# A change to a kernel

A Trainium2 kernel in raw Bass. Each change is traced through the code before it is run; then its result is given, and at the end why.

## The inputs

From the reference program:

~~~python
D_MODEL = 1024
BATCH = 1
SEQ = 256
DEPTH = 2
HALF = D_MODEL // 2
HGRN_HEADS = 4
HGRN_DIM = HALF // HGRN_HEADS
HGRN_CHUNK = 64
FOX_HEADS = 8
FOX_DIM = HALF // FOX_HEADS
LRU_WIDTH = HALF
LRU_BLOCKS = 8
LRU_BLOCK_DIM = LRU_WIDTH // LRU_BLOCKS
LRU_C = 8.0
CONV_WIDTH = 4
SB_HEADS = 8
SB_DIM = HALF // SB_HEADS
Q_BLOCK = 128
D_FF = -(-8 * D_MODEL // (3 * 256)) * 256
N_EVEN = (DEPTH + 1) // 2
N_ODD = DEPTH // 2
ALPHA = (2 * DEPTH) ** 0.25
BETA = (8 * DEPTH) ** -0.25
EVEN_IN = 7 * HALF + FOX_HEADS
ODD_IN = 2 * LRU_WIDTH + 3 * HALF
EPS = 1e-5
N_EVEN_2 = (DEPTH + 1) // 2
N_ODD_2 = DEPTH // 2
EPS_2 = 1e-6
NEG = -1e30
TINY = 1e-30
D_FF_2 = 2816
NUM_BUCKETS = 32
MAX_DISTANCE = 2048
N_BIAS_COLS = 16
MLA_HEADS = 8
MLA_Q_RANK = 256
MLA_KV_RANK = 128
MLA_NOPE = 64
MLA_ROPE = 32
MLA_V = 64
MLA_QK_DIM = MLA_NOPE + MLA_ROPE
ROPE_THETA = 10000.0
DIL_PATTERNS = ((128, 1), (512, 4), (2048, 16))
DIL_HEADS_PER_GROUP = 4
DIL_HEAD_DIM = 64
DIL_BIAS_COL0 = 0
def setup_inputs(seed=0):
    out = dict(first_inputs(seed))
    for name, value in second_inputs(seed + 1).items():
        if name != "x":
            out[name + "_2"] = value
    return out
def setup_inputs(seed=0):
    import zlib
    import numpy as np
    out = dict(_drawn_inputs(seed))
    spreads = {}
    factors = {'ev_fox_bf': 64.0,
     'hgrn_lb': 5.408,
     'ev_hgrn_norm_g': 8.0,
     'od_conv_b': 3.952,
     'od_gate_a_b': 8.0,
     'od_gate_x_b': 8.0,
     'mla_q_a_norm_2': 7.171,
     'mla_kv_a_norm_2': 4.145,
     'mla_q_norm_2': 6.943,
     'mla_k_norm_2': 7.062,
     'dil_q_norm_2': 8.0,
     'dil_k_norm_2': 8.0,
     'swa_q_norm_2': 8.0,
     'swa_k_norm_2': 8.0,
     'swa_sinks_2': 200.0,
     'nsa_q_norm_2': 8.0,
     'nsa_k_norm_2': 8.0,
     'nsa_cmp_pos_2': 3.539,
     'ffn2_norm_2': 3.333}
    for name, (base, spread) in spreads.items():
        noise = np.random.default_rng([zlib.crc32(name.encode()), seed]).standard_normal(out[name].shape)
        drawn = base * np.exp(spread * noise) if base else spread * noise
        out[name] = __import__('jax').numpy.asarray(drawn.astype(out[name].dtype))
    for name, factor in factors.items():
        out[name] = (out[name] * factor).astype(out[name].dtype)
    return out
~~~

## The kernel

This version passes the check below. Parts that the changes do not touch are left out, as marked.

~~~python
from contextlib import ExitStack
from dataclasses import dataclass
import numpy as np
import concourse.bass as bass
from concourse import mybir
F32 = mybir.dt.float32
F32R = mybir.dt.float32r
ALU = mybir.AluOpType
ACT = mybir.ActivationFunctionType
AX = mybir.AxisListType
P = 128
S = 256
TT = S // P
D = 1024
KD = D // P
# ... lines 16 to 19 left out
ALPHA = 4 ** 0.25
# ... lines 21 to 25 left out
WARM = 0
SLOT = 4096
BANK = 512
# ... lines 29 to 38 left out
class Mark:
    def __init__(self, nc, name):
        self.sem = nc.alloc_semaphore(name)
        self.at = 0
    def after(self, n):
        return self.sem, self.at + n
    def passed(self, n):
        self.at += n
# ... lines 47 to 56 left out
        self.sem = nc.alloc_semaphore(name)
        self.n = 0
    def done(self, eng, ins):
        self.n += 1
        ins.then_inc(self.sem, 1)
        eng.wait_ge(self.sem, self.n)
# ... lines 63 to 67 left out
class Core:
    def __init__(self, nc, w, out):
        self.nc, self.w, self.out = nc, w, out
        sb = nc.alloc_sbuf_tensor
        self.ident = sb("ident", [P, P], F32)
# ... lines 73 to 75 left out
        self.x = sb("residual", [P, TT, D], F32)
        self.xn = sb("normed", [P, TT, D], F32)
        self.act_both = sb("act_both", [P, KD, 2, S], F32R)
        self.act_hi, self.act_lo = self.act_both[:, :, 0, :], self.act_both[:, :, 1, :]
        self.layer = sb("layer", [P, LAYER], F32)
# ... lines 81 to 84 left out
        self.spare = sb("gains_and_squares", [P, 3, D], F32)
        self.gb, self.scratch = self.spare[:, 0:2, :], self.spare[:, 2, :]
        self.r_rows = sb("rrms_rows", [P, S], F32)
        self.cols = sb("param_cols", [P, P], F32)
        self.cols2 = sb("param_cols2", [P, P], F32)
        self.st = sb("stats", [P, 64], F32)
        self.small = sb("small_tables", [P, w["const_small"].shape[1]], F32)
        self.bias_dram = nc.dram_tensor("bias_rows_dram", (28, 3 * P), F32).ap()
        self.ps = nc.alloc_psum_tensor("banks", [P, 8, BANK], F32)
        self.diag = sb("diag_rrms", [P, TT, P], F32)
        self.eps = sb("eps", [P, 2], F32)
# ... lines 96 to 101 left out
        self.summed = Mark(nc, "summed")
        self.mean_ready = Mark(nc, "mean_ready")
        self.split_ready = Mark(nc, "split_ready")
# ... lines 105 to 109 left out
        self.hidden_hi = Mark(nc, "hidden_hi")
        self.hidden_split = Mark(nc, "hidden_split")
        self.cross_copied = Mark(nc, "cross_copied")
        self.gate_up_summed = Mark(nc, "gate_up_summed")
# ... lines 114 to 119 stand in the diff
        self.product_copied = Mark(nc, "product_copied")
        self.scores_ready = Mark(nc, "scores_ready")
        self.logits_ready = Mark(nc, "logits_ready")
        self.probs_ready = Mark(nc, "probs_ready")
# ... lines 124 to 128 left out
        self.root_ready = Mark(nc, "root_ready")
        self.normed_ready = Mark(nc, "normed_ready")
        self.flipped = Mark(nc, "flipped")
        self.flip_copied = Mark(nc, "flip_copied")
# ... lines 133 to 149 left out
        self.dve = Steps(nc, "dve_steps")
# ... lines 151 to 156 left out
    def slot_view(self, j, k, n, at=0):
# ... lines 158 to 198 left out
        for layer in range(2):
# ... lines 200 to 220 left out
    def layer_views(self, *shapes):
        views, at = [], 0
# ... lines 223 to 232 left out
    def split_hi(self, act, until):
        for n in range(self.next_hi, until):
# ... lines 235 to 239 left out
            act.activation(self.hi(n), part.raw, ACT.Copy).then_inc(self.part_hi, 1)
        self.next_hi = max(self.next_hi, until)
    def split_lo(self, dve, until):
        for n in range(self.next_lo, until):
            part = self.parts[n]
            dve.wait_ge(self.part_hi, n + 1)
            dve.tensor_tensor(self.lo(n), part.raw, self.hi(n).bitcast(F32), ALU.subtract).then_inc(self.part_split, 1)
            if part.closes:
                dve.wait_ge(self.part_split, n + 1)
                dve.sem_inc(self.weights_used, 1)
        self.next_lo = max(self.next_lo, until)
# ... lines 251 to 264 left out
PARAM_AT = {}
# ... lines 266 to 270 left out
HEAD_GAINS = ["dil_q_norm_2", "dil_k_norm_2", "swa_q_norm_2", "swa_k_norm_2", "nsa_q_norm_2",
              "nsa_k0", "nsa_k1", "nsa_k2"]
GAIN_AT = {name: i for i, name in enumerate(HEAD_GAINS)}
LN_AT = {"ln_g": len(HEAD_GAINS), "ln_b": len(HEAD_GAINS) + 4 * KD}
# ... lines 275 to 284 left out
def begin(k):
    nc, w, ps = k.nc, k.w, k.ps
    with nc.Block() as block:
# ... lines 288 to 293 left out
        def _(act):
            for q in range(0, KD, 2):
                act.wait_ge(*k.flipped.after(q // 2 + 1))
                act.activation(k.act_hi[:, q:q + 2], ps[:, 4 + q // 2, :], ACT.Copy).then_inc(k.flip_copied.sem, 1)
# ... lines 298 to 307 left out
        def _(pe):
            pe.wait_ge(*k.consts_ready.after(1))
            pe.wait_ge(*k.x_loaded.after(16 * TT))
            for q in range(KD):
# ... lines 312 to 314 left out
                if q % 2:
                    ins.then_inc(k.flipped.sem, 1)
        @block.vector
        def _(dve):
            dve.memset(k.eps[:, 0:1], EPS_LN)
            dve.memset(k.eps[:, 1:2], EPS_RMS)
            for q in range(0, KD, 2):
                dve.wait_ge(*k.flip_copied.after(q // 2 + 1))
# ... lines 323 to 336 left out
    for name, row in LN_AT.items():
# ... lines 338 to 342 left out
def parameters(k, rows, rows2, table, rel, bias, n_loads):
    with k.nc.Block() as block:
        @block.tensor
        def _(pe):
            pe.wait_ge(*k.params_loaded.after(16 * n_loads))
            pe.transpose(k.ps[:, 0, 0:N_ROWS], rows[0:N_ROWS, :], k.ident[0:N_ROWS, 0:N_ROWS])
            pe.transpose(k.ps[:, 1, 0:N_ROWS2], rows2[0:N_ROWS2, :], k.ident[0:N_ROWS2, 0:N_ROWS2])
# ... lines 350 to 352 left out
        def _(dve):
            dve.wait_ge(*k.pe_a.after(1))
            dve.tensor_copy(bias[:], k.ps[0:BIAS_HEADS, 2, 0:3 * P]).then_inc(k.dve_a.sem, 1)
            dve.tensor_copy(k.cols[:, 0:N_ROWS], k.ps[:, 0, 0:N_ROWS])
            dve.tensor_copy(k.cols2[:, 0:N_ROWS2], k.ps[:, 1, 0:N_ROWS2])
        @block.sync
        def _(sp):
            sp.wait_ge(*k.dve_a.after(1))
            sp.dma_start(k.bias_dram, bias[:]).then_inc(k.bias_stored.sem, 16)
    k.params_loaded.passed(16 * n_loads)
    k.pe_a.passed(1)
    k.dve_a.passed(1)
# ... lines 365 to 439 stand in the diff
            if rows:
                dve.tensor_scalar(half_r, r, 0.5, None, ALU.mult)
                for t in range(TT):
                    ins = dve.tensor_scalar(k.diag[:, t], k.ident[:], r[:, t:t + 1], None, ALU.mult)
                ins.then_inc(k.rows_ready.sem, 1)
    @block.scalar
# ... lines 446 to 508 stand in the diff
        for t in (1, 0):
            acc = k.ps[:, 2 * t:2 * t + 2, :].rearrange("p b n -> p (b n)")
            dve.wait_ge(*k.acc[t])
            dve.scalar_tensor_tensor(out=k.x[:, t], in0=acc, scalar=scale[:, t:t + 1], in1=k.x[:, t],
                                     op0=ALU.mult, op1=ALU.add).then_inc(k.normed_ready.sem, 1)
    @block.sync
    def _(sp):
        for t in (1, 0):
            sp.wait_ge(*k.normed_ready.after(2 - t))
            sp.dma_start(k.out[0, P * t:P * t + P, :], k.x[:, t]).then_inc(k.stored.sem, 16)
        sp.wait_ge(*k.stored.after(16 * TT))
    k.normed_ready.passed(TT)
# ... lines 521 to 525 left out
def product(k, block, name, kt, pieces, enter=None, ahead=2, then="sqrt_and_others", loads=(), scaled=False):
    ps = k.ps
    first, n0 = k.first[name], k.part0[name]
    per = kt // 2
    n1 = n0 + per * len(pieces)
# ... lines 531 to 536 stand in the diff
    def bank(i, n):
        return 2 * (i % 2) + n
    @block.scalar
    def _(act):
        def copy_results(i):
            kind, dst, width = pieces[i]
            for n in range(done[i + 1] - done[i]):
                if n == 0:
                    act.wait_ge(k.part_used, n0 + per * (i + 1))
                if kind == "token":
                    if scaled and n == 0 and i == 0:
                        act.wait_ge(*k.r_ready)
                    act.activation(dst(n), ps[:, bank(i, n), 0:width], ACT.Copy,
                                   scale=k.r[:, n:n + 1] if scaled else 1.0).then_inc(k.product_copied.sem, 1)
                else:
                    rows, tiles = min(P, width), -(-min(S, width) // P)
                    act.activation(dst(n), ps[0:rows, bank(i, n), 0:S * tiles].rearrange("p (m s) -> p m s", m=tiles),
                                   ACT.Copy).then_inc(k.product_copied.sem, 1)
        for i in range(len(pieces)):
            k.split_hi(act, n0 + per * (i + 1))
            if i:
                copy_results(i - 1)
        k.split_hi(act, n1 + ahead)
        copy_results(len(pieces) - 1)
        if then:
# ... lines 562 to 567 stand in the diff
        def multiply(i, g, e, kind, width, t=None):
            n, q = n0 + per * i + g, 2 * g + e
            wh, wl = k.hi(n), k.lo(n)
            start, stop = q == 0, q == kt - 1
            if kind == "feature":
                for m in range(-(-width // P)):
                    c = slice(P * m, min(P * m + P, width))
                    out = ps[0:min(P, width - P * m), bank(i, m // 2), S * (m % 2):S * (m % 2) + S]
                    ins = split_products(pe, out, (wh[:, e, c], wl[:, e, c]),
                                         (k.act_hi[:, q, :], k.act_lo[:, q, :]), start and m % 2 == 0, stop,
                                         skip_group_check=True)
                return ins
            c = slice(P * t, P * t + P)
            out = ps[:, 2 * t + i if kind == "acc" else bank(i, t), 0:width]
            return split_products(pe, out, (k.act_hi[:, q, c], k.act_lo[:, q, c]), (wh[:, e, :], wl[:, e, :]),
                                  start, stop)
        for i, (kind, dst, width) in enumerate(pieces):
            if i >= 2 and done[i - 1]:
                pe.wait_ge(*k.product_copied.after(done[i - 1]))
            for g in range(per):
                n = n0 + per * i + g
# ... lines 589 to 595 left out
                for e in range(2):
                    if i == 0 and ready:
                        pe.wait_ge(*ready[2 * g + e])
                    for t in range(1 if kind == "feature" else TT):
                        ins = multiply(i, g, e, kind, width, t)
                ins.then_inc(k.part_used, 1)
    @block.sync
    def _(sp):
        for dst, src in loads:
# ... lines 605 to 616 stand in the diff
    first, n0 = k.first[name], k.part0[name]
    n1 = n0 + 2 * FT
    BODY = 4
# ... lines 620 to 627 stand in the diff
        def sb(part, shape, dt):
            return ctx.enter_context(nc.sbuf_tensor(f"{name}_{part}", shape, dt))
        silu, hid = sb("silu", [P, 2, S], F32), sb("hidden", [P, 2, S], F32)
        cross, total = (k.xn[:, i, :].rearrange("p (f u s) -> p f u s", f=2, u=2) for i in range(2))
        hid_hi, hid_lo = (sb(n, [P, 2, S], F32R) for n in ("hidden_hi", "hidden_lo"))
        dn_hi, dn_lo = (sb(n, [P, 2, 2, BANK], F32R) for n in ("down_hi", "down_lo"))
# ... lines 634 to 636 left out
        def at(eng, mark, f, turn):
            eng.wait_ge(mark.sem, turn * BODY + (mark.at + f + 1))
# ... lines 639 to 641 left out
        def part(f, u):
            return n0 + 2 * f + u
# ... lines 644 to 646 left out
        def _(pe):
            def products(f, u, q):
                bank = ps[:, 4 + 2 * (f % 2) + u, :]
# ... lines 650 to 673 left out
            for q in range(KD):
                pe.wait_ge(*ready[q])
# ... lines 676 to 697 left out
        FIRST = 2
        turns = (FT - FIRST - BODY) // BODY
        LAST = FIRST + BODY * turns
# ... lines 701 to 709 left out
        def _(act):
            def gate_up_hi(f, turn):
                if f % 2 == 0:
                    arrived(act, f, 0, turn)
                for u in range(2):
                    act.activation(k.hi(part(f, u)), k.parts[part(f, u)].raw, ACT.Copy).then_inc(k.part_hi, 1)
            def down_hi(f, turn):
# ... lines 717 to 720 left out
                act.activation(dn_hi[:, f % 2], raw_down(f), ACT.Copy).then_inc(k.down_hi.sem, 1)
            def step(f, turn):
                bank = 4 + 2 * (f % 2)
# ... lines 724 to 726 left out
                act.activation(cross[:, f % 2], ps[:, bank:bank + 2, S:2 * S], ACT.Copy).then_inc(k.cross_copied.sem, 1)
# ... lines 728 to 734 left out
                act.activation(hid_hi[:, f % 2, :], hid[:, f % 2, :], ACT.Copy).then_inc(k.hidden_hi.sem, 1)
# ... lines 736 to 750 left out
        def _(dve):
            def gate_up_lo(f, turn):
                for u in range(2):
                    at_part(dve, k.part_hi, f, u, turn)
                    n = part(f, u)
                    dve.tensor_tensor(k.lo(n), k.parts[n].raw, k.hi(n).bitcast(F32),
                                      ALU.subtract).then_inc(k.part_split, 1)
            def down_lo(f, turn):
                at(dve, k.down_hi, f, turn)
                dve.tensor_tensor(dn_lo[:, f % 2], raw_down(f), dn_hi[:, f % 2].bitcast(F32),
                                  ALU.subtract).then_inc(k.down_split.sem, 1)
                if f % 2:
                    at(dve, k.down_split, f, turn)
                    dve.sem_inc(k.weights_used, 2)
            def step(f, turn):
                bank = 4 + 2 * (f % 2)
                gate = total[:, f % 2, 0, :]
                at(dve, k.cross_copied, f, turn)
                if f >= 2:
                    at(dve, k.hidden_ready, f - 2, turn)
                if scaled:
                    k_gate = dve.tensor_tensor(gate, ps[:, bank, 0:S], cross[:, f % 2, 0, :], ALU.add)
                    k_gate.then_inc(k.gate_summed.sem, 1)
                    at(dve, k.gate_summed, f, turn)
                    dve.tensor_tensor(gate, gate, k.r_rows[:], ALU.mult).then_inc(k.gate_up_summed.sem, 1)
                    dve.tensor_tensor(total[:, f % 2, 1, :], ps[:, bank + 1, 0:S], cross[:, f % 2, 1, :],
                                      ALU.add).then_inc(k.up_summed.sem, 1)
                    at(dve, k.up_summed, f, turn)
                else:
                    dve.tensor_tensor(total[:, f % 2], ps[:, bank:bank + 2, 0:S], cross[:, f % 2],
                                      ALU.add).then_inc(k.gate_up_summed.sem, 1)
                    at(dve, k.gate_up_summed, f, turn)
                at(dve, k.silu_ready, f, turn)
                if f >= 2:
                    at(dve, k.hidden_split, f - 2, turn)
                dve.tensor_tensor(hid[:, f % 2, :], total[:, f % 2, 1, :], silu[:, f % 2, :],
                                  ALU.mult).then_inc(k.hidden_ready.sem, 1)
# ... lines 788 to 793 stand in the diff
                    gate_up_lo(f + 2, turn)
                else:
                    k.split_lo(dve, n1 + min(ahead, 3, 2 * (f + 3 - FT)))
                if f + 1 < FT - 1:
                    down_lo(f + 1, turn)
            k.split_lo(dve, n0 + RING)
            down_lo(0, 0)
            if scaled:
                dve.wait_ge(*k.pe_c.after(1))
# ... lines 803 to 808 stand in the diff
            def pair(c, turn):
                for down in range(2):
                    j = first + 2 * c + down
                    sp.wait_ge(k.weights_used, turn * 4 + (j - SLOTS + 1))
                    for dst, src in k.items[j]:
                        step = turn * (512 * D if down else 512)
                        sp.dma_start(dst, bass.AP(src.tensor, src.offset + step, src.ap))\
                          .then_inc(k.weights_in[j % SLOTS], 16)
            turns = (pairs - 3) // 2
            with sp.Fori(0, turns) as turn:
                for c in (2, 3):
# ... lines 820 to 825 stand in the diff
    for mark in (k.down_hi, k.down_split, k.hidden_hi, k.hidden_split, k.cross_copied, k.gate_up_summed, k.silu_ready,
                 k.hidden_ready):
        mark.passed(FT)
    if scaled:
# ... lines 830 to 833 left out
def softmax_attention(k, softmaxes, first_tile, base=None, fill=(0, 0, 0)):
    nc, ps = k.nc, k.ps
    M, G = len(softmaxes), len(softmaxes[0]["units"])
    DEPTH, DIAGS, FLIPS = max(6, 3 * G), 3, 6
    LAG = 2
# ... lines 839 to 845 left out
    with ExitStack() as ctx:
        def sb(name, shape):
            return ctx.enter_context(nc.sbuf_tensor(f"att{k.uid()}_{name}", shape, F32))
# ... lines 849 to 854 left out
        block = ctx.enter_context(nc.Block())
        @block.tensor
        def _(pe):
            def scores(m):
                for u, x in enumerate(softmaxes[m]["units"]):
                    n = m * G + u
                    bank = ps[:, n % 4, :]
# ... lines 862 to 881 left out
            def values(m):
                h = heads[m]
                pair = h // 2
                new_head = m == 0 or heads[m - 1] != h
                whole = ps[:, 6 + pair % 2, :]
                if new_head and h % 2 == 0:
                    if pair >= 2:
                        pe.wait_ge(*k.heads_done.after(pair - 1))
# ... lines 890 to 911 left out
        def _(dve):
# ... lines 913 to 953 left out
            def lower_part(pair):
                dve.wait_ge(*k.act_b.after(pair + 1))
                tile = first_tile + pair
                dve.tensor_tensor(k.act_lo[:, tile], ps[:, 6 + pair % 2, 0:S], k.act_hi[:, tile].bitcast(F32),
                                  ALU.subtract).then_inc(k.heads_done.sem, 1)
# ... lines 959 to 976 left out
        def _(act):
            def exponentials(m):
# ... lines 979 to 983 left out
                for u in range(G):
# ... lines 985 to 987 left out
                    for t in range(TT):
                        a, b = blocks[t]
                        ins = act.activation(probs[:, n % DEPTH, a:b], logits[:, n % DEPTH, a:b], ACT.Exp,
                                             bias=top[:, t:t + 1], scale=-1.0, accum_out=rows[:, m, t, u:u + 1])
                    ins.then_inc(k.probs_ready.sem, 1)
            for i in range(M + LAG + 1):
                if i < M:
                    exponentials(i)
                pair = last_of_pair(i - LAG - 1) if i > LAG else None
# ... lines 997 to 1007 left out
def transpose_mix(k, tiles):
    ps = k.ps
    with k.nc.Block() as block:
        @block.tensor
        def _(pe):
            for n, q in enumerate(tiles):
                for t in range(TT):
                    ins = pe.transpose(ps[:, n % 8, P * t:P * t + P], k.xn[:, t, P * q:P * q + P], k.ident[:])
                ins.then_inc(k.flipped.sem, 1)
        @block.scalar
        def _(act):
            for n, q in enumerate(tiles):
                act.wait_ge(*k.flipped.after(n + 1))
                act.activation(k.act_hi[:, q], ps[:, n % 8, 0:S], ACT.Copy).then_inc(k.act_a.sem, 1)
# ... lines 1022 to 1033 left out
def hgrn(k, q, z, v, g, key):
    nc, ps, w = k.nc, k.ps, k.w
    H = HGRN_HEADS
    with ExitStack() as ctx:
        def sb(name, shape):
            return ctx.enter_context(nc.sbuf_tensor(f"hgrn_{name}", shape, F32))
        masks = k.xn[:, 0, :].rearrange("p (l n) -> p l n", n=P)
        B = k.xn[:, 1, :].rearrange("p (h s) -> p h s", h=H)
# ... lines 1042 to 1047 left out
        ssq, rms = sb("ssq", [P, TT * H]), sb("rms", [P, TT * H])
        row = k.cols[:, PARAM_AT["hgrn_lb"]:PARAM_AT["hgrn_lb"] + 12]
# ... lines 1050 to 1096 left out
        with nc.Block() as block:
            @block.vector
            def _(dve):
                flat = B.rearrange("p h s -> p (h s)")
# ... lines 1101 to 1215 left out
    k.act.done(act, act.activation(a, a, ACT.Exp, scale=-1.0))
    return act.activation(a, a, ACT.Ln, bias=1.0)
def fox(k, q, key, v, f):
    nc = k.nc
    H = 8
    with ExitStack() as ctx:
        def sb(name, shape):
            return ctx.enter_context(nc.sbuf_tensor(f"fox_{name}", shape, F32))
# ... lines 1224 to 1259 left out
        stage, block = new_stage(k)
# ... lines 1261 to 1267 left out
def rg_lru(k, xr, gr, meanwhile):
    nc, ps, w = k.nc, k.ps, k.w
    with ExitStack() as ctx:
        def sb(name, shape):
            return ctx.enter_context(nc.sbuf_tensor(f"lru_{name}", shape, F32))
# ... lines 1273 to 1281 left out
        with nc.Block() as block:
# ... lines 1283 to 1291 left out
            def _(act):
                act.preload_act_table_set("natural_log_exp_and_others")
                log_sigmoid_parts(k, act, None, None, lam, sl[:], 0).then_inc(k.act_a.sem, 1)
                for n in range(2 * NH):
                    t, which = n // 2, n % 2
                    act.wait_ge(*k.pe_a.after(n + 1))
                    act.activation((ig if which else r)[:, t, :], ps[:, n, 0:S], ACT.Sigmoid,
                                   bias=(col["od_gate_x_b"] if which else col["od_gate_a_b"])[:, t:t + 1])\
# ... lines 1300 to 1302 left out
                for t in range(NH):
                    act.activation(a[:, t, :], r[:, t, :], ACT.Exp, scale=sp8[:, t:t + 1]).then_inc(k.act_b.sem, 1)
# ... lines 1305 to 1308 left out
                act.activation(g3[:], g3[:], ACT.Tanh, scale=0.7978845608028654).then_inc(k.act_b.sem, 1)
                act.wait_ge(*k.dve_b.after(3))
                act.activation(u[:], u[:], ACT.Sqrt).then_inc(k.act_b.sem, 1)
                act.wait_ge(*k.dve_b.after(4))
                act.activation(k.act_hi[:, 0:NH, :], g3[:], ACT.Copy).then_inc(k.act_b.sem, 1)
# ... lines 1314 to 1327 left out
            def _(dve):
# ... lines 1329 to 1339 left out
                dve.sem_inc(k.dve_a.sem, 1)
# ... lines 1341 to 1344 left out
                dve.sem_inc(k.dve_b.sem, 1)
# ... lines 1346 to 1354 left out
                dve.sem_inc(k.dve_b.sem, 1)
# ... lines 1356 to 1392 left out
def stick_breaking(k, q, key, v, minus, shut, tri):
    nc, ps = k.nc, k.ps
    H = 8
    W = 3 * P
    with ExitStack() as ctx:
        def sb(name, shape):
            return ctx.enter_context(nc.sbuf_tensor(f"stick_{name}", shape, F32))
        la, lom, lw, wt = (sb(n, [P, 2, W]) for n in ("la", "lom", "lw", "wt"))
        with nc.Block() as block:
# ... lines 1402 to 1438 left out
            def _(act):
# ... lines 1440 to 1451 left out
                for i in range(H + 2):
# ... lines 1453 to 1456 left out
                    if i >= 3 and i % 2:
                        pair = (i - 3) // 2
                        act.wait_ge(*k.heads_ready.after(2 * pair + 2))
# ... lines 1460 to 1462 left out
            def _(dve):
# ... lines 1464 to 1477 left out
                def finish(pair):
                    dve.wait_ge(*k.act_b.after(pair + 1))
                    dve.tensor_tensor(k.act_lo[:, NH + pair], ps[:, 6 + pair % 2, 0:S],
                                      k.act_hi[:, NH + pair].bitcast(F32), ALU.subtract).then_inc(k.heads_done.sem, 1)
# ... lines 1482 to 1492 left out
def odd_layer(k, stage, block, enter):
    with ExitStack() as ctx:
        def sb(name, shape):
            return ctx.enter_context(k.nc.sbuf_tensor(f"od_{name}", shape, F32))
# ... lines 1497 to 1499 left out
        product(k, block, "od_in", KD, [feature(xr), feature(gr), feature(qd), feature(kd),
                                        ("token", lambda t: vd[:, t, :], HALF)], enter)
# ... lines 1502 to 1509 left out
def first_block(k):
    sb = k.nc.sbuf_tensor
    with ExitStack() as ctx:
        rows, rows2 = (ctx.enter_context(sb(n, [P, P], F32)) for n in ("param_rows", "param_rows2"))
        table, rel, bias = (ctx.enter_context(sb(n, shape, F32)) for n, shape in (
            ("bias_table", [32 + MASK_SETS, 3 * P]), ("bias_rel", [32 + MASK_SETS, BIAS_HEADS]),
            ("bias_rows", [BIAS_HEADS, 3 * P])))
        loads = param_loads(k, rows, rows2, table, rel)
# ... lines 1518 to 1528 stand in the diff
MASK_SETS = 5
BIAS_HEADS = 12 + 8 + 8
def bias_tables():
    n = np.maximum(DELTA, 0)
    nf = np.maximum(n, 1).astype(np.float32)
# ... lines 1534 to 1566 left out
def mla(k, z):
    nc, ps, w = k.nc, k.ps, k.w
    H, QK = MLA_H, MLA_QK
    with ExitStack() as ctx:
        def sb(name, shape):
            return ctx.enter_context(nc.sbuf_tensor(f"mla_{name}", shape, F32))
        qT, kT = sb("qT", [QK, H, S]), sb("kT", [QK, H, S])
        kv = sb("kv", [P, TT, H, P])
        with ExitStack() as inner:
            def sbi(name, shape):
                return inner.enter_context(nc.sbuf_tensor(f"mla_{name}", shape, F32))
# ... lines 1578 to 1582 left out
            gains = sbi("gains", [P, 2, QK])
# ... lines 1584 to 1586 left out
            with nc.Block() as block:
                @block.sync
                def _(sp):
                    sp.dma_start(gains[:, 0], w["mla_q_norm_2"].to_broadcast([P, QK])).then_inc(k.loaded.sem, 16)
                    sp.dma_start(gains[:, 1], w["mla_k_norm_2"].to_broadcast([P, QK])).then_inc(k.loaded.sem, 16)
                @block.scalar
                def _(act):
                    for t in range(TT):
                        for i, (a, b) in enumerate(lat):
                            act.activation(cn[:, t, a:b], z[:, t, a:b], ACT.Square,
                                           scale=(b - a) ** -0.5, accum_out=ss[:, 2 * t + i:2 * t + i + 1])\
                               .then_inc(k.act_a.sem, 1)
                    act.wait_ge(*k.dve_a.after(1))
                    act.activation(ss[:], ss[:], ACT.Sqrt).then_inc(k.act_a.sem, 1)
# ... lines 1601 to 1683 left out
            with nc.Block() as block:
                @block.gpsimd
                def _(pool):
                    k.pool.done(pool, pool.tensor_copy(qk[:, 1, :, :, 0:MLA_NOPE], kv[:, :, :, 0:MLA_NOPE]))
                    pool.sem_inc(k.pool_a.sem, 1)
                    pool.wait_ge(*k.dve_a.after(2))
                    rotary(k, pool, k.pool, 1)
                    pool.sem_inc(k.pool_a.sem, 1)
                @block.scalar
                def _(act):
                    act.activation(sq[:, 0], qk[:, 0], ACT.Square, scale=QK ** -0.5).then_inc(k.act_a.sem, 1)
                    act.wait_ge(*k.pool_a.after(1))
                    act.activation(sq[:, 1], qk[:, 1], ACT.Square, scale=QK ** -0.5).then_inc(k.act_a.sem, 1)
                    act.wait_ge(*k.dve_a.after(1))
                    act.activation(s2[:], s2[:], ACT.Sqrt).then_inc(k.act_a.sem, 1)
                    for n in range(2 * H // 2):
# ... lines 1700 to 1702 left out
                        act.activation(dst, ps[0:QK, n, :].rearrange("p (h s) -> p h s", h=2), ACT.Copy,
                                       scale=1.0 if which else QK ** -0.5).then_inc(k.act_b.sem, 1)
                @block.vector
                def _(dve):
# ... lines 1707 to 1712 left out
                    for which in (1, 0):
# ... lines 1714 to 1717 left out
                        if which:
                            dve.sem_inc(k.dve_a.sem, 1)
                    rotary(k, dve, k.dve, 0)
                    dve.sem_inc(k.dve_b.sem, 1)
# ... lines 1722 to 1745 left out
def norm_and_flip(k, name, src, n_blocks, q_blocks, dst, tiles, gates=None):
    nc, ps = k.nc, k.ps
    B = n_blocks
    with ExitStack() as ctx:
        def sb(part, shape):
            return ctx.enter_context(nc.sbuf_tensor(f"{name}_{part}", shape, F32))
# ... lines 1752 to 1854 left out
def dilated(k, z, bias):
    with ExitStack() as ctx:
        qkT = ctx.enter_context(k.nc.sbuf_tensor("dil_qkT", [P, 12, S], F32))
        at = 416
# ... lines 1859 to 1873 left out
def latent_layer(k, stage, block, enter):
    z, bias = k.layer_views((TT, 2720), (12, S))
# ... lines 1876 to 1887 left out
def compressed(k, z, zT, q_tile, gate, vblk, prT):
    nc, ps, w = k.nc, k.ps, k.w
# ... lines 1890 to 1892 left out
    with ExitStack() as ctx:
        def sb(name, shape):
            return ctx.enter_context(nc.sbuf_tensor(f"cmp_{name}", shape, F32))
# ... lines 1896 to 1903 left out
        with nc.Block() as block:
# ... lines 1905 to 1909 left out
            def _(pool):
                at = PARAM_AT["nsa_cmp_pos_2"]
# ... lines 1912 to 1958 left out
            def _(act):
# ... lines 1960 to 1968 left out
                for u in range(2):
                    r = slice(HD * u, HD * u + HD)
                    ins = act.activation(kcT[r, :, u, 0:C], ps[r, 7, 0:GC].rearrange("p (g c) -> p g c", g=G), ACT.Copy,
                                         scale=k.cols2[r, gain:gain + 1])
# ... lines 1973 to 1976 left out
            def _(dve):
# ... lines 1978 to 2005 left out
                flat = lg[:].rearrange("p t h c -> p (t h) c")
# ... lines 2007 to 2030 left out
def sparse_layer(k, stage, block, enter):
    nc, w = k.nc, k.w
    assert S // 64 <= 16
    with ExitStack() as ctx:
        def sb(name, shape):
            return ctx.enter_context(nc.sbuf_tensor(f"cd_{name}", shape, F32))
        z, bias = k.layer_views([TT, 2072], [16, S])
# ... lines 2038 to 2085 left out
def second_block(k, stage, block):
    for layer in range(2):
        norm1 = PARAM_AT["ffn1_norm_2"] + KD * layer
        if layer == 0:
            enter = dict(residual=(ALPHA, 1.0), layer_norm=(1, 1), rms=norm1, rows=True)
        else:
            enter = dict(residual=(1.0, half_r), rms=norm1, rows=True)
# ... lines 2093 to 2102 left out
        enter = dict(residual=(1.0, 1.0), rms=PARAM_AT["ffn2_norm_2"] + KD * layer, rows=True)
# ... lines 2104 to 2108 left out
    stage, block = first_block(k)
# ... lines 2110 to 2125 left out
~~~

## The check

Each version is built for the chip and then run in the instruction-level simulator with its race detector on. The run must end, and the outputs must be finite and agree with the reference within bounds. A version can fail by a data race, a semaphore race, a deadlock, NaN or inf, wrong values, a read of memory that it has not written, or a refusal by the build. The simulator fills memory that was never written with NaN and refuses most reads of bytes that still belong to an earlier tile.

## Change 1, to the kernel above

~~~diff
--- before.py
+++ after.py
@@ -114,6 +114,7 @@
         self.gate_summed = Mark(nc, "gate_summed")
         self.up_summed = Mark(nc, "up_summed")
         self.gains_loaded = Mark(nc, "gains_loaded")
+        self.finished = Mark(nc, "finished")
         self.silu_ready = Mark(nc, "silu_ready")
         self.hidden_ready = Mark(nc, "hidden_ready")
         self.down_used = Mark(nc, "down_used")
@@ -365,75 +366,90 @@
 def keep_warm(k, pe, n, bank):
     for _ in range(n):
         pe.matmul(k.ps[:, bank, 0:S], k.ones[:, 0:P], k.ones[:], start=True, stop=True)
-def load_gains(k, block, layer_norm):
+def load_gains(k, block, layer_norm, gains):
+    k.gains = gains
     @block.sync
     def _(sp):
         i, j = layer_norm
-        if k.normed_ready.at:
-            sp.wait_ge(*k.normed_ready.after(0))
+        if k.finished.at:
+            sp.wait_ge(*k.finished.after(0))
         for n, name in enumerate(("ln_g", "ln_b")):
             row = k.w[name][i, j:j + 1, :]
-            sp.dma_start(k.gb[:, n], row.to_broadcast([P, D])).then_inc(k.gains_loaded.sem, 16)
+            sp.dma_start(gains[:, n], row.to_broadcast([P, D])).then_inc(k.gains_loaded.sem, 16)
     k.gains_loaded.passed(32)
 def norm(k, block, residual, layer_norm=None, rms=None, rows=False):
     ps, x, st = k.ps, k.x, k.st
+    late = layer_norm is not None and rms is None
     def two(c):
         return st[:, c:c + 2]
     SUM, NEG_MEAN, VAR, STD, RSTD, SSQ, ROOT = (two(c) for c in range(0, 14, 2))
     r, half_r = two(14), two(16)
+    BN, MV, SHIFT = st[:, 18:30], st[:, 30:32], st[:, 32:33]
     k.r = r
     a, b = residual
     banks = (2, 3, 6, 7)
     def flat(t):
         return ps[:, 2 * t:2 * t + 2, :].rearrange("p b n -> p (b n)")
-    def pair(j):
-        return ps[:, banks[j], :].rearrange("p (q s) -> p q s", q=2)
-    def place(q):
-        j, e = (q // 2, q % 2) if rms is None else (q % 4, q // 4)
-        return banks[j], S * e
     def tile(q):
-        bank, c = place(q)
-        return ps[:, bank, c:c + S]
-    order = range(KD) if rms is None else (0, 4, 1, 5, 2, 6, 3, 7)
+        return ps[:, banks[q % 4], S * (q // 4):S * (q // 4) + S]
+    def affine(q):
+        if late:
+            return [k.cols2[:, c:c + 1] for c in ln_columns(layer_norm, q)]
+        return [k.cols[:, rms + q:rms + q + 1]]
     @block.vector
     def _(dve):
         for t in (1, 0):
             dve.wait_ge(*k.acc[t])
-            if a == 1.0:
+            if layer_norm is None:
                 by = b[:, t:t + 1] if not isinstance(b, float) else b
-                ins = dve.scalar_tensor_tensor(out=x[:, t], in0=flat(t), scalar=by, in1=x[:, t],
-                                               op0=ALU.mult, op1=ALU.add)
-                ins.then_inc(k.summed.sem, 1)
+                dve.scalar_tensor_tensor(out=x[:, t], in0=flat(t), scalar=by, in1=x[:, t],
+                                         op0=ALU.mult, op1=ALU.add).then_inc(k.summed.sem, 1)
+            elif t:
+                k.dve.done(dve, dve.scalar_tensor_tensor(out=x[:, 1], in0=x[:, 1], scalar=a, in1=flat(1), op0=ALU.mult,
+                                                         op1=ALU.add, accum_out=SUM[:, 1:2]))
+                dve.tensor_scalar(NEG_MEAN[:, 1:2], SUM[:, 1:2], -1.0 / D, None, ALU.mult).then_inc(k.mean_ready.sem, 1)
             else:
-                ins = dve.scalar_tensor_tensor(out=x[:, t], in0=x[:, t], scalar=a, in1=flat(t), op0=ALU.mult,
-                                               op1=ALU.add, accum_out=SUM[:, t:t + 1])
+                k.dve.done(dve, dve.scalar_tensor_tensor(out=x[:, 0], in0=x[:, 0], scalar=a, in1=flat(0), op0=ALU.mult,
+                                                         op1=ALU.add))
         if layer_norm is not None:
-            k.dve.done(dve, ins)
-            k.dve.done(dve, dve.tensor_scalar(NEG_MEAN, SUM, -1.0 / D, None, ALU.mult))
+            dve.bn_stats(BN[:, 0:6], x[:, 0, 0:BANK])
+            k.dve.done(dve, dve.bn_stats(BN[:, 6:12], x[:, 0, BANK:D]))
+            k.dve.done(dve, dve.bn_aggr(MV, BN))
             dve.sem_inc(k.mean_ready.sem, 1)
+        if late:
+            dve.wait_ge(*k.root_ready.after(1))
+            k.dve.done(dve, dve.reciprocal(RSTD[:, 1:2], STD[:, 1:2]))
+            dve.tensor_scalar(SHIFT, NEG_MEAN[:, 1:2], RSTD[:, 1:2], None, ALU.mult).then_inc(k.mean_ready.sem, 1)
+            dve.wait_ge(*k.root_ready.after(2))
+            k.dve.done(dve, dve.reciprocal(RSTD[:, 0:1], STD[:, 0:1]))
+            dve.tensor_scalar(x[:, 0], x[:, 0], MV[:, 0:1], RSTD[:, 0:1], ALU.subtract, ALU.mult)\
+               .then_inc(k.normed_ready.sem, 1)
+        elif layer_norm is not None:
+            gains = k.gains
             dve.wait_ge(*k.gains_loaded.after(0))
             for t in (1, 0):
-                dve.scalar_tensor_tensor(out=k.xn[:, t], in0=x[:, t], scalar=NEG_MEAN[:, t:t + 1], in1=k.gb[:, 0],
-                                         op0=ALU.add, op1=ALU.mult)
+                dve.scalar_tensor_tensor(out=k.xn[:, t], in0=x[:, t], scalar=NEG_MEAN[:, 1:2] if t else MV[:, 0:1],
+                                         in1=gains[:, 0], op0=ALU.add if t else ALU.subtract, op1=ALU.mult)
             for t in (1, 0):
                 dve.wait_ge(*k.root_ready.after(2 - t))
                 k.dve.done(dve, dve.reciprocal(RSTD[:, t:t + 1], STD[:, t:t + 1]))
-                for h in range(2):
-                    c = slice(BANK * h, BANK * h + BANK)
-                    dve.scalar_tensor_tensor(out=x[:, t, c], in0=k.xn[:, t, c], scalar=RSTD[:, t:t + 1],
-                                             in1=k.gb[:, 1, c], op0=ALU.mult, op1=ALU.add)\
-                       .then_inc(k.normed_ready.sem, 1)
-        if rms is None:
-            for j in range(KD // 2):
-                dve.wait_ge(*k.flip_copied.after(j + 1))
-                dve.tensor_tensor(k.act_lo[:, 2 * j:2 * j + 2], pair(j), k.act_hi[:, 2 * j:2 * j + 2].bitcast(F32),
-                                  ALU.subtract).then_inc(k.split_ready.sem, 1)
-        else:
-            for q in range(KD):
-                dve.wait_ge(*k.flip_copied.after(q + 1))
-                dve.scalar_tensor_tensor(out=k.act_lo[:, q], in0=tile(q), scalar=k.cols[:, rms + q:rms + q + 1],
+                dve.scalar_tensor_tensor(out=x[:, t], in0=k.xn[:, t], scalar=RSTD[:, t:t + 1], in1=gains[:, 1],
+                                         op0=ALU.mult, op1=ALU.add).then_inc(k.normed_ready.sem, 1)
+        for q in range(KD):
+            dve.wait_ge(*k.flip_copied.after(q + 1))
+            if late:
+                g, h = affine(q)
+                rest = k.scratch[:, S * (q % 4):S * (q % 4) + S]
+                if q >= 4:
+                    dve.wait_ge(*k.split_ready.after(q - 3))
+                k.dve.done(dve, dve.scalar_tensor_tensor(out=rest, in0=tile(q), scalar=g,
+                                                         in1=k.act_hi[:, q].bitcast(F32), op0=ALU.mult, op1=ALU.subtract))
+                dve.tensor_scalar(k.act_lo[:, q], rest, h, None, ALU.add).then_inc(k.split_ready.sem, 1)
+            else:
+                dve.scalar_tensor_tensor(out=k.act_lo[:, q], in0=tile(q), scalar=affine(q)[0],
                                          in1=k.act_hi[:, q].bitcast(F32), op0=ALU.mult, op1=ALU.subtract)\
                    .then_inc(k.split_ready.sem, 1)
+        if rms is not None:
             dve.wait_ge(*k.root_ready.after(3 if layer_norm is not None else 1))
             k.dve.done(dve, dve.reciprocal(r, ROOT))
             dve.sem_inc(k.rows_ready.sem, 1)
@@ -446,63 +462,74 @@
     def _(act):
         if layer_norm is not None:
             act.wait_ge(*k.mean_ready.after(1))
-            for t in (1, 0):
-                k.act.done(act, act.activation(k.scratch, x[:, t], ACT.Square, bias=NEG_MEAN[:, t:t + 1],
-                                               accum_out=VAR[:, t:t + 1]))
-                act.activation(STD[:, t:t + 1], VAR[:, t:t + 1], ACT.Sqrt, bias=k.eps[:, 0:1], scale=1.0 / D)\
-                   .then_inc(k.root_ready.sem, 1)
+            k.act.done(act, act.activation(k.scratch, x[:, 1], ACT.Square, bias=NEG_MEAN[:, 1:2],
+                                           accum_out=VAR[:, 1:2]))
+            act.activation(STD[:, 1:2], VAR[:, 1:2], ACT.Sqrt, bias=k.eps[:, 0:1], scale=1.0 / D)\
+               .then_inc(k.root_ready.sem, 1)
+            act.wait_ge(*k.mean_ready.after(2))
+            act.activation(STD[:, 0:1], MV[:, 1:2], ACT.Sqrt, bias=k.eps[:, 0:1]).then_inc(k.root_ready.sem, 1)
+        if late:
+            act.wait_ge(*k.mean_ready.after(3))
+            act.activation(x[:, 1], x[:, 1], ACT.Identity, bias=SHIFT, scale=RSTD[:, 1:2]).then_inc(k.root_ready.sem, 1)
         def square(t):
             if layer_norm is None:
                 act.wait_ge(*k.summed.after(2 - t))
             else:
-                act.wait_ge(*k.normed_ready.after(4 - 2 * t))
+                act.wait_ge(*k.normed_ready.after(2 - t))
             return act.activation(k.scratch, x[:, t], ACT.Square, scale=D ** -0.5, accum_out=SSQ[:, t:t + 1])
         if rms is not None:
             square(1)
-        if rms is None:
-            for j in range(KD // 2):
-                act.wait_ge(*k.flipped.after(j + 1))
-                act.activation(k.act_hi[:, 2 * j:2 * j + 2], pair(j), ACT.Copy).then_inc(k.flip_copied.sem, 1)
-        else:
-            for q in range(KD):
-                if q < 4:
-                    act.wait_ge(*k.flipped.after(q + 1))
-                else:
-                    act.wait_ge(*k.split_ready.after(q - 3))
-                act.activation(k.act_hi[:, q], tile(q), ACT.Copy, scale=k.cols[:, rms + q:rms + q + 1])\
-                   .then_inc(k.flip_copied.sem, 1)
+        for q in range(KD):
+            if q < 4:
+                act.wait_ge(*k.flipped.after(q + 1))
+            else:
+                act.wait_ge(*k.split_ready.after(q - 3))
+            if late:
+                g, h = affine(q)
+                act.activation(k.act_hi[:, q], tile(q), ACT.Identity, bias=h, scale=g).then_inc(k.flip_copied.sem, 1)
+            else:
+                act.activation(k.act_hi[:, q], tile(q), ACT.Copy, scale=affine(q)[0]).then_inc(k.flip_copied.sem, 1)
         if rms is not None:
             k.act.done(act, square(0))
             act.activation(ROOT, SSQ, ACT.Sqrt, bias=k.eps[:, 1:2]).then_inc(k.root_ready.sem, 1)
     @block.tensor
     def _(pe):
-        if layer_norm is not None:
-            keep_warm(k, pe, WARM, 5)
         for t in (1, 0):
-            for n, q in enumerate(order):
-                if layer_norm is None:
-                    if n == 0:
-                        pe.wait_ge(*k.summed.after(2 - t))
-                elif rms is None and q == 0:
-                    pe.wait_ge(*k.normed_ready.after(3 - 2 * t))
-                elif n == 0 or rms is None and q == KD // 2:
-                    pe.wait_ge(*k.normed_ready.after(4 - 2 * t))
-                bank, c = place(q)
-                ins = pe.transpose(ps[:, bank, c + P * t:c + P * t + P], x[:, t, P * q:P * q + P], k.ident[:])
-                if n % 2 and t == 0:
+            if layer_norm is None:
+                pe.wait_ge(*k.summed.after(2 - t))
+            elif late:
+                pe.wait_ge(*(k.root_ready.after(3) if t else k.normed_ready.after(1)))
+            else:
+                pe.wait_ge(*k.normed_ready.after(2 - t))
+            for m, q in enumerate((0, 4, 1, 5, 2, 6, 3, 7)):
+                c = S * (q // 4) + P * t
+                ins = pe.transpose(ps[:, banks[q % 4], c:c + P], x[:, t, P * q:P * q + P], k.ident[:])
+                if m % 2 and t == 0:
                     ins.then_inc(k.flipped.sem, 1)
     k.summed.passed(TT if layer_norm is None else 0)
-    k.mean_ready.passed(layer_norm is not None)
-    k.root_ready.passed((2 if layer_norm is not None else 0) + (rms is not None))
-    k.normed_ready.passed(2 * TT if layer_norm is not None else 0)
+    k.mean_ready.passed((2 + late) if layer_norm is not None else 0)
+    k.root_ready.passed((2 + late + (rms is not None)) if layer_norm is not None else 1)
+    k.normed_ready.passed(0 if layer_norm is None else 1 if late else TT)
     k.flipped.passed(KD // 2)
-    k.flip_copied.passed(KD // 2 if rms is None else KD)
-    ready = [k.split_ready.after((q // 2 if rms is None else q) + 1) for q in range(KD)]
-    k.split_ready.passed(KD // 2 if rms is None else KD)
+    k.flip_copied.passed(KD)
+    ready = [k.split_ready.after(q + 1) for q in range(KD)]
+    k.split_ready.passed(KD)
     k.r_ready = k.rows_ready.after(1)
     k.diag_ready = k.rows_ready.after(2)
     k.rows_ready.passed((1 + rows) if rms is not None else 0)
+    k.unfinished = late
     return ready, half_r
+def finish_norm(k, dve, op):
+    for t in range(TT):
+        if op == 0 and t == 0:
+            dve.wait_ge(*k.gains_loaded.after(0))
+        ins = dve.tensor_tensor(k.x[:, t], k.x[:, t], k.gb[:, op], (ALU.mult, ALU.add)[op])
+    k.dve.done(dve, ins)
+    if op:
+        dve.sem_inc(k.finished.sem, 1)
+def ln_columns(layer_norm, q):
+    i, j = layer_norm
+    return [LN_AT[name] + KD * (2 * i + j) + q for name in ("ln_g", "ln_b")]
 def store_result(k, block, scale):
     @block.vector
     def _(dve):
@@ -531,6 +558,9 @@
     ready = None
     if enter:
         ready, _ = norm(k, block, **enter)
+    late = bool(enter) and k.unfinished
+    if late:
+        load_gains(k, block, enter["layer_norm"], k.gb)
     done = [0]
     for kind, dst, width in pieces:
         done.append(done[-1] + {"token": TT, "feature": -(-width // S), "acc": 0}[kind])
@@ -562,6 +592,10 @@
             act.preload_act_table_set(then)
     @block.vector
     def _(dve):
+        if late:
+            for op in range(2):
+                k.split_lo(dve, n0 + 12 + 2 * op)
+                finish_norm(k, dve, op)
         k.split_lo(dve, n1 + min(ahead, 2))
     @block.tensor
     def _(pe):
@@ -605,12 +639,11 @@
             sp.dma_start(dst, src).then_inc(k.params_loaded.sem, 16)
         k.load_weights(sp, first + len(pieces) + SLOTS)
     k.product_copied.passed(done[-1])
+    k.finished.passed(late)
     if pieces[-1][0] == "acc":
         k.acc = [(k.part_used, n1), k.acc_done.after(1)]
         k.acc_done.passed(1)
-def out_product(k, block, name, kt, gains=None):
-    if gains is not None:
-        load_gains(k, block, gains)
+def out_product(k, block, name, kt):
     product(k, block, name, kt, [("acc", None, BANK)] * 2, then=None)
 def feed_forward(k, block, name, enter, gains=None, ahead=RING, then="sqrt_and_others"):
     ps, nc = k.ps, k.nc
@@ -620,8 +653,9 @@
     pairs = FT // 2
     scaled = enter.get("rows", False)
     ready, half_r = norm(k, block, **enter)
-    if gains is not None:
-        load_gains(k, block, gains)
+    late = k.unfinished
+    if late:
+        load_gains(k, block, enter["layer_norm"], k.gb)
     def item(f, down):
         return first + 2 * (f // 2) + down
     with ExitStack() as ctx:
@@ -788,6 +822,8 @@
                 at(dve, k.hidden_hi, f, turn)
                 dve.tensor_tensor(hid_lo[:, f % 2, :], hid[:, f % 2, :], hid_hi[:, f % 2, :].bitcast(F32),
                                   ALU.subtract).then_inc(k.hidden_split.sem, 1)
+                if late and f in (LAST, LAST + 1):
+                    finish_norm(k, dve, f - LAST)
                 if f == FT - 1:
                     down_lo(f, turn)
                 if f + 2 < FT:
@@ -803,6 +839,8 @@
                 k.dve.done(dve, dve.tensor_copy(k.r_rows[:], ps[:, 0, 0:S]))
             k.next_lo = n1
             steps(dve, step)
+        if gains is not None:
+            load_gains(k, block, gains, k.layer[:, 0:2 * D].rearrange("p (n d) -> p n d", n=2))
         @block.sync
         def _(sp):
             assert k.issued == first + SLOTS
@@ -820,6 +858,7 @@
                     pair(c, turn)
             k.issued = first + 2 * (2 + 2 * turns)
             k.load_weights(sp, first + FT + SLOTS)
+    k.finished.passed(late)
     k.acc = [k.acc_done.after(2), k.acc_done.after(1)]
     k.acc_done.passed(2)
     k.down_used.passed(FT - 1)
@@ -1518,11 +1557,11 @@
         begin(k)
         even_layer(k, loads, lambda: parameters(k, rows, rows2, table, rel, bias, len(loads)))
     stage, block = new_stage(k)
-    out_product(k, block, "ev_out", KD, gains=(0, 0))
-    feed_forward(k, block, "ffn0", dict(residual=(ALPHA, 1.0), layer_norm=(0, 0)), gains=(0, 1))
+    out_product(k, block, "ev_out", KD)
+    feed_forward(k, block, "ffn0", dict(residual=(ALPHA, 1.0), layer_norm=(0, 0)))
     odd_layer(k, stage, block, dict(residual=(ALPHA, 1.0), layer_norm=(0, 1)))
     stage, block = new_stage(k)
-    out_product(k, block, "od_out", KD, gains=(1, 0))
+    out_product(k, block, "od_out", KD)
     feed_forward(k, block, "ffn1", dict(residual=(ALPHA, 1.0), layer_norm=(1, 0)), gains=(1, 1))
     return stage, block
 DELTA = np.arange(3 * P) - (P - 1)
~~~

### Trace

1. The hunks in order:
 - `Core`: new Mark `finished`.
 - `load_gains`: takes a destination, records `k.gains`, waits on `finished` where it used to wait on `normed_ready`; still raises `gains_loaded` by 32 for two DMAs.
 - `norm`: `late` form (layer norm without rms), `BN/MV/SHIFT` in `st[18:33]`, bn_stats for token tile 0, changed counts on `mean_ready`, `root_ready`, `normed_ready`, `flip_copied`, `split_ready`; the tile order is now one for all forms (banks 2, 3, 6, 7).
 - `finish_norm`, `ln_columns`: gain and shift put into `x` later, and columns of `cols2`.
 - `product`: late load into `k.gb`, two `finish_norm` calls between lower splits, `finished.passed(late)`.
 - `out_product`: gains dropped.
 - `feed_forward`: late load into `k.gb`, `finish_norm` at `f in (LAST, LAST + 1)`, a second `load_gains` into `k.layer[:, 0:2 * D]` when `gains` is given.
 - `first_block`: only ffn1 still passes gains, `(1, 1)`.

2. Counts in `norm`, late form. `mean_ready`: the NEG_MEAN `tensor_scalar` gives 1, `dve.sem_inc` 2, SHIFT 3; `passed(2 + late)` is 3. `root_ready`: STD of tile 1, STD of tile 0, Identity on `x[:, 1]`, so 3, and `2 + late + 0` is 3. `normed_ready`: one, passed 1. With layer norm and rms: mean 2, root 2 + ROOT = 3, normed 2, passed 2, 3, 2. Without layer norm: root 1, passed 1. All agree.

3. Does the vector queue read a statistic too early? SHIFT reads `NEG_MEAN[:, 1:2]` after `root_ready.after(1)`, which the scalar queue raises only after `mean_ready.after(1)`. `MV` is read after `k.dve.done` on bn_aggr, and RSTD after its own `done`. The `sem_inc` to `mean_ready` follows `done` waits on later vector instructions, so the first increment has already landed. Each bn_stats takes 512 fp32 and writes 6 columns; BN has 12. No gap here.

4. Is `x[:, 1]` written under a reader? The Square on it is followed by `k.act.done`, then Identity writes it on the same queue. bn_stats reads only `x[:, 0]`. The PE waits `root_ready.after(3)` before transposing tile 1 and `normed_ready.after(1)` before tile 0. The banks 2 and 3 that it overwrites held `flat(1)`, read by the vector instruction whose `done` precedes `mean_ready`. Closed.

5. Do the scalar and vector engines meet in a PSUM bank? The Trainium skill's PSUM page forbids two engines in one bank and quadrant at once. The pair order 0,4 | 1,5 | 2,6 | 3,7 raises `flipped` to 1..4. Trip q=0: ACT on bank 2 after flipped 1, DVE on it after flip_copied 1 while ACT is in bank 3. Trip q=4: ACT waits split_ready 1, so DVE has left bank 2; DVE's q=4 waits flip_copied 5 while ACT is in bank 3. Trip q=7: ACT waits split 4, DVE waits copied 8. No collision. The `rest` slot of q=4 reuses columns 0..255 of `scratch` after `split_ready.after(1)`, the completion of its reader. The Square that used `scratch` finished before any transpose.

6. Does `finish_norm` overwrite `x` under a PE read? The vector queue has passed flip_copied 8, which depends on every transpose. In feed_forward FT = 22, turns = (22 - 2 - 4)//4 = 4, LAST = 18; f=18 multiplies, f=19 adds, outside the loop body 2..5. The multiply ends in `done`, so the add reads landed data. In the odd product n0+12 and n0+14 lie inside 5*4 = 20 parts. Closed, provided `gb` has landed, which rests on the gains wait.

7. `gb` reuse between layers: ffn0's load does not wait (`finished.at` is 0), od_in's waits finished 1, ffn1's waits finished 2. Each `sem_inc(finished)` follows `done` on the add. Ordered.

8. `k.layer[:, 0:2048]` for the gains of `(1, 1)`: the od_out stage comes after the odd layer's blocks. The next `norm` reads it after its `gains_loaded` wait. Later `z` sits at the same columns, but its copies follow `part_used`, whose matmuls wait for `ready`, raised after the gains reads on the vector queue. `bias` starts at 2*2720 = 5440. Closed.

9. How do the two loads in ffn1 share `gains_loaded`? The preceding layer norms are ffn0 (32) and od_in (64). In ffn1 the late `load_gains(... k.gb)` makes `at` 96. The vector function is traced next, and at op 0, t 0 `dve.wait_ge(*k.gains_loaded.after(0))` asks for 96. Then `load_gains(k, block, gains, k.layer...)` adds two more DMAs raising the same semaphore, towards 128.

10. Is the second pair held back until the first has landed or been waited for? Its only wait is `sp.wait_ge(*k.finished.after(0))`. `finished.passed(late)` comes at the end of feed_forward, so both loads wait for the same value, 2, already reached. The sync queue therefore issues four DMAs back to back: two into `gb`, two into `k.layer`, with no wait for the vector engine between them. The weight-loading function comes after both. What ffn1's own `finish_norm` raises, `finished` to 3, is not what the second pair waits for.

11. Can queue order save the wait for 96? The Trainium skill's DMA page states that DMA completion is not FIFO per issuing engine, and that two DMAs in flight on one semaphore can let a wait pass early because later partial completions fill the count. From 64, the needed 32 can come from any mixture of four DMAs giving 64. Step 9's wait thus has several possible sets of increments. It also leaves the read of `k.gb[:, 0]` without a guaranteed order after its writes. By f=18 the transfers would in time have finished, so values would probably be right, but timing is not an ordering. The old code kept the loads apart: its next load waited on `normed_ready`, reached after the previous gains were used, with only one pair per stage.

12. Weighing: counts, banks, `x` and the layer area hold. The fault is the shared `gains_loaded` in ffn1, present on every build of this program as a wait at 96 with increments up to 128 in flight. A race detector would name the ambiguous semaphore wait first; the unordered read of `gb` is the same fault seen from memory. The forecast is a semaphore race.

Verdict before the run: it fails with a semaphore race (chance of passing: 12 in 100).

### Result

The version passed the check. It also gave the right result on a Trainium2 chip.

## Why change 1 passed

A near version failed with a data race:

~~~text
RaceCondition: Single-core race (core 0)
WRITE(gains_and_squares) without proper synchronization with prior op READ(gains_and_squares) which is DVE instruction #172, but this WRITE is only synchronized with DVE instructions through #171.
[cut]
~~~

From that version to this one:

~~~diff
--- before.py
+++ after.py
@@ -440,7 +440,10 @@
             if late:
                 g, h = affine(q)
-                k.dve.done(dve, dve.scalar_tensor_tensor(out=k.scratch[:, 0:S], in0=tile(q), scalar=g,
+                rest = k.scratch[:, S * (q % 4):S * (q % 4) + S]
+                if q >= 4:
+                    dve.wait_ge(*k.split_ready.after(q - 3))
+                k.dve.done(dve, dve.scalar_tensor_tensor(out=rest, in0=tile(q), scalar=g,
                                                          in1=k.act_hi[:, q].bitcast(F32), op0=ALU.mult, op1=ALU.subtract))
-                dve.tensor_scalar(k.act_lo[:, q], k.scratch[:, 0:S], h, None, ALU.add).then_inc(k.split_ready.sem, 1)
+                dve.tensor_scalar(k.act_lo[:, q], rest, h, None, ALU.add).then_inc(k.split_ready.sem, 1)
             else:
                 dve.scalar_tensor_tensor(out=k.act_lo[:, q], in0=tile(q), scalar=affine(q)[0],
~~~

The lines that changed from the near version decide the reported race. There, every tile used `k.scratch[:, 0:S]`. The `tensor_scalar` of tile q read it, and the next tile's `scalar_tensor_tensor` wrote it with only `flip_copied` awaited, which for no tile covers that read: from tile 4 on it implies only the split of the tile four earlier. The message asks for synchronization with the DVE read #172, likely that `tensor_scalar`. Here tiles 0 to 3 write four separate 256-column slots, and tile 4 returns to slot 0 only after `dve.wait_ge(*k.split_ready.after(q - 3))`, which is the completion of tile 0's read. Tiles 5 to 7 repeat this.

The other delicate place is ffn1. Two pairs of gain DMAs may be in flight on `gains_loaded`, and the wait for 96 alone does not identify the first pair. `finish_norm` runs at f = 18 and 19, however. Tile 18's weights are item `first + 18`, issued by the sync function that follows both gain loads. By the Trainium skill's DMA page, each engine's semaphore write lands after every earlier write from that engine. If the weight load uses all 16 engines, its full count therefore implies that all gains have landed. How the checker orders these DMAs is not shown.

The trace in hindsight. The forecast was wrong at step 11. It took from the DMA page that partial completions can mix, and concluded that nothing ordered `k.gb` before its read except timing. It assumed that `gains_loaded` was the only link. The same page says that a semaphore write is strongly ordered across an engine's queues. The printed guard `f in (LAST, LAST + 1)`, with LAST = 18, and the loop over `pair(c, turn)` show that the vector queue gets there only after weights issued behind the four gain DMAs have been used. The full count of those weights is the missing link, given 16 engines. Step 12 then turned an ambiguous count into a forecast checker failure, though no printed rule says that the checker rejects such a count. Step 11 also erred in saying that the old code had only one pair per stage: `out_product(k, block, "ev_out", KD, gains=(0, 0))` and `feed_forward(..., gains=(0, 1))` loaded two pairs in one stage, and only the wait on `normed_ready` kept them apart.

Step 10 was right that four DMAs go out together. Step 5 visited the place that the near version broke, but closed the slot of tile 4 without saying that four separate slots protect tiles 1 to 3.

To carry over. When loads share a semaphore, check whether the reader also depends on the full count of a later DMA on the same queue that uses the same SDMA engines. When a scratch area is reused on one engine, check each rewrite for a wait on the previous reader's completion.
